# A change to a kernel

A Trainium2 kernel in raw Bass for eight cores. Each change is traced through the code before it is run; then its result is given, and at the end why.

## The inputs

From the reference program:

~~~python
D_MODEL = 1024
BATCH = 8
SEQ = 4096
DEPTH = 1
HEAD_DIM = 64
A_HEADS = D_MODEL // (2 * HEAD_DIM)
A_KV_HEADS = max(1, A_HEADS // 4)
A_WINDOW = 128
B_HEADS = D_MODEL // (2 * HEAD_DIM)
B_PATTERNS = ((128, 1), (512, 4), (2048, 16))
BLOCK = 128
ROPE_THETA = 10000.0
EPS = 1e-6
NEG = -1e30
A_WIDTH = A_HEADS * HEAD_DIM
A_KV_WIDTH = A_KV_HEADS * HEAD_DIM
B_WIDTH = B_HEADS * HEAD_DIM
MIX_WIDTH = A_WIDTH + B_WIDTH
IN_SPLITS = (A_WIDTH, A_KV_WIDTH, A_KV_WIDTH, A_WIDTH, B_WIDTH, B_WIDTH, B_WIDTH, B_WIDTH)
IN_WIDTH = sum(IN_SPLITS)
def setup_inputs(seed: int = 0) -> dict:
    key = jax.random.key(seed)
    ks = jax.random.split(key, 10)
    f32 = jnp.float32
    x = jax.random.normal(ks[0], (BATCH, SEQ, D_MODEL), f32)
    norm_gain = 1.0 + 0.1 * jax.random.normal(ks[1], (DEPTH, D_MODEL), f32)
    w_in = jax.random.normal(ks[2], (DEPTH, D_MODEL, IN_WIDTH), f32) * D_MODEL ** -0.5
    q_norm_a = 1.0 + 0.1 * jax.random.normal(ks[3], (DEPTH, HEAD_DIM), f32)
    k_norm_a = 1.0 + 0.1 * jax.random.normal(ks[4], (DEPTH, HEAD_DIM), f32)
    sinks_a = 0.5 * jax.random.normal(ks[5], (DEPTH, A_HEADS), f32)
    q_norm_b = 1.0 + 0.1 * jax.random.normal(ks[6], (DEPTH, HEAD_DIM), f32)
    k_norm_b = 1.0 + 0.1 * jax.random.normal(ks[7], (DEPTH, HEAD_DIM), f32)
    w_out = jax.random.normal(ks[8], (DEPTH, MIX_WIDTH, D_MODEL), f32) * MIX_WIDTH ** -0.5
    return {"x": x, "norm_gain": norm_gain, "w_in": w_in,
            "q_norm_a": q_norm_a, "k_norm_a": k_norm_a, "sinks_a": sinks_a,
            "q_norm_b": q_norm_b, "k_norm_b": k_norm_b, "w_out": w_out}
~~~

## The kernel

This version passes the check below. Parts that the changes do not touch are left out, as marked.

~~~python
import math
import numpy as np
import ml_dtypes
import concourse.bass as bass
import concourse.mybir as mybir
from collections import namedtuple
from contextlib import ExitStack
from concourse.bass_utils import run_bass_kernel_spmd
F32 = mybir.dt.float32
BF16 = mybir.dt.bfloat16
AF = mybir.ActivationFunctionType
ALU = mybir.AluOpType
S = 4096
D = 1024
E_IN = 3328
NCORES = 8
EPS = 1e-6
TB = 512
NTB = S // TB
NR, NA, NJJ = 4, 4, 32
C_QA, C_KA, C_VA, C_GA, C_QB, C_KB, C_VB, C_GB = 0, 512, 640, 768, 1280, 1792, 2304, 2816
QK = ([(C_QA + 128 * i, 0, "q", i) for i in range(4)] + [(C_KA, 1, "k", 0)]
      + [(C_QB + 128 * i, 2, "q", 4 + i) for i in range(4)]
      + [(C_KB + 128 * i, 3, "k", 1 + i) for i in range(4)])
NQK = len(QK)
GATE = [C_GA + 128 * i for i in range(4)] + [C_GB + 128 * i for i in range(4)]
WBLOCKS = [(0, 512), (512, 1024), (1280, 1792), (1792, 2304), (2304, 2816), (1024, 1280), (2816, 3328)]
def wblock(col):
    return next(i for i, (a, b) in enumerate(WBLOCKS) if a <= col < b)
V_AFTER = {2: 0, 5: 1, 8: 2, 12: 3}
GROUPS = []
for _n in range(NTB):
# ... lines 33 to 45 stand in the diff
    x = dt("x", [S, D], F32, "ExternalInput")
    w_in = dt("w_in", [D, E_IN], F32, "ExternalInput")
    w_out = dt("w_out", [D, D], F32, "ExternalInput")
    gain_pc = dt("gain_pc", [128, 8], F32, "ExternalInput")
    gvec = dt("gvec", [128, 4], F32, "ExternalInput")
    sinks_rep = dt("sinks_rep", [128, 4], F32, "ExternalInput")
# ... lines 52 to 80 stand in the diff
        w16 = sb("w16", [128, 8, E_IN], BF16)
        gain_sb = sb("gain_sb", [128, 8], F32)
# ... lines 83 to 89 stand in the diff
        junk16 = sb("junk16", [128, D], BF16)
        ss = sb("ss", [128, 32], F32)
        rstd = sb("rstd", [128, 32], F32)
        xsT = [sb(f"xsT{i}", [128, 8, TB], BF16) for i in range(2)]
        cosb = [sb(f"cosb{i}", [128, TB], F32) for i in range(2)]
        sinb = [sb(f"sinb{i}", [128, TB], F32) for i in range(2)]
        sq16 = [sb(f"sq16_{i}", [128, TB], BF16) for i in range(NCH)]
        qc16 = [sb(f"qc16_{i}", [128, TB], BF16) for i in range(NCH)]
        rinv = [sb(f"rinv{i}", [128, TB], F32) for i in range(NCH)]
        ta = [sb(f"ta{i}", [128, TB], F32) for i in range(NCH)]
        tb = [sb(f"tb{i}", [128, TB], F32) for i in range(NCH)]
        tc = [sb(f"tc{i}", [128, TB], F32) for i in range(NCH)]
# ... lines 102 to 118 stand in the diff
        s_g16, s_vb, s_va = sem("s_g16"), sem("s_vb"), sem("s_va")
        def chain(n, i):
            return n * NQK + i
        is_q = lambda k: QK[k % NQK][2] == "q"
        qs_of_slot = lambda k: sum(is_q(x) for x in range(k % NST, k + 1, NST))
        ks_upto = lambda k: sum(not is_q(x) for x in range(k + 1))
        def wait_o16_free(e, k):
            if k >= NST:
                if is_q(k - NST):
                    e.wait_ge(d_o16[k % NST], 16 * qs_of_slot(k - NST))
# ... lines 129 to 162 stand in the diff
                e.wait_ge(s_sq, k + 1)
                if k >= 2:
# ... lines 165 to 198 stand in the diff
                if k >= 1:
                    e.wait_ge(s_ss, k)
                e.activation(out=junk16[:], in_=xt[k % NXT][:], func=AF.Square, accum_out=ss[:, k:k + 1]).then_inc(s_ss, 1)
            def rms(k0, k1):
                e.wait_ge(s_ss, k1)
# ... lines 204 to 228 stand in the diff
                cs = k % NCH
                e.wait_ge(s_ms, k + 1)
                if k >= NCH:
                    e.wait_ge(s_o16, k - NCH + 1)
                e.activation(out=rinv[cs][:], in_=ms_ps[k % 2][:], func=AF.Ln, bias=EPS).then_inc(s_lnv, 1)
                e.wait_ge(s_lnv, k + 1)
                e.activation(out=rinv[cs][:], in_=rinv[cs][:], func=AF.Exp, scale=-0.5,
                             bias=(-math.log(8.0) if QK[i][2] == "q" else 0.0)).then_inc(s_rinv, 1)
            def gate(n, g, gi):
                s = gi % NST
# ... lines 239 to 273 stand in the diff
                    i = e.tensor_scalar(out=w16[:, dc, c0:c1_], in0=wst[h % NWS][:, x, 0:c1_ - c0],
                                        scalar1=gain_sb[:, dc:dc + 1], scalar2=None, op0=ALU.mult)
                i.then_inc(s_w, 1)
# ... lines 277 to 286 stand in the diff
                if i == 0:
# ... lines 288 to 297 stand in the diff
                e.wait_ge(s_rinv, k + 1)
                wait_o16_free(e, k)
                e.tensor_tensor(out=o16[k % NST][:], in0=tc[k % NCH][:], in1=rinv[k % NCH][:],
                                op=ALU.mult).then_inc(s_o16, 1)
            def copy_vb(n, g, j):
                k = n * 4 + j
# ... lines 304 to 338 stand in the diff
                c0, c1_ = WBLOCKS[h // 2]
                if h >= NWS:
                    e.wait_ge(s_w, h - NWS + 1)
                e.dma_start(out=wst[h % NWS][:, :, 0:c1_ - c0], in_=w_view[:, 4 * (h % 2):4 * (h % 2) + 4, c0:c1_]).then_inc(d_ws[h % NWS], 16)
            def add(k):
                cs = k % NCH
                e.wait_ge(s_ta, k + 1)
                e.wait_ge(s_tb, k + 1)
                if k >= NCH:
                    e.wait_ge(s_o16, k - NCH + 1)
                e.tensor_tensor(out=tc[cs][:], in0=ta[cs][:], in1=tb[cs][:], op=ALU.add).then_inc(s_tc, 1)
            def to_token_order(k):
                x = ks_upto(k) - 1
                e.wait_ge(s_o16, k + 1)
                if x >= NKP:
                    e.wait_ge(d_kp[x % NKP], 16 * (x // NKP))
                e.tensor_copy(out=kp16[x % NKP][:].rearrange("p (j a r) -> p r a j", a=NA, r=NR),
                              in_=o16[k % NST][:].rearrange("p (r a j) -> p r a j", a=NA, r=NR)).then_inc(s_kp, 1)
            e.wait_ge(d_xt[3], 64)
            for h in range(7):
                load_weights(h)
            weights_at = {3: (7, 8), 6: (9, 10), 9: (11, 12), 11: (13,)}
            for k in range(NTB * NQK):
                add(k)
# ... lines 363 to 376 stand in the diff
                for a in range(NA):
                    e.dma_start(out=xt[k % NXT][32 * a:32 * a + 32, :], in_=xv[k // 4][k % 4][a]).then_inc(d_xt[k % NXT], 16)
            def load_tables(n):
                if n >= 2:
                    e.wait_ge(s_tb, (n - 1) * NQK)
                e.dma_start(out=cosb[n % 2][:], in_=T["cosT"][:, n * TB:(n + 1) * TB]).then_inc(d_cs[n % 2], 16)
                e.dma_start(out=sinb[n % 2][:], in_=T["sinT"][:, n * TB:(n + 1) * TB]).then_inc(d_cs[n % 2], 16)
            def store_qk(n, i):
                k = chain(n, i)
                cols = slice(n * TB, (n + 1) * TB)
                if is_q(k):
                    e.wait_ge(s_o16, k + 1)
                    e.dma_start(out=T["QTs"][QK[i][3]][:, cols], in_=o16[k % NST][:]).then_inc(d_o16[k % NST], 16)
                else:
# ... lines 391 to 428 stand in the diff
                        store_gate(n, 7)
            nks = ks_upto(NTB * NQK - 1)
            for s in range(NST):
                e.wait_ge(d_o16[s], 16 * sum(is_q(x) for x in range(s, NTB * NQK, NST)))
                e.wait_ge(d_g16[s], 16 * (NTB * 8 // NST))
            for s in range(NKP):
# ... lines 435 to 440 stand in the diff
            block.vector(vector)
            block.gpsimd(gpsimd)
            block.sync(sync)
M_A1, M_B1, M_B4, M_B4F, M_B16, M_B16F = range(6)
NMASK = 6
LAG = 3
NWIN, NU = 2, 16
Job = namedtuple("Job", "u w c dil n r half mask col0 group first last")
Group = namedtuple("Group", "u w c kind n r last fin")
def make_jobs():
    jobs, groups = [], []
    for u in range(NU):
        w, c = u // 8, u % 8
        plans = []
        if c >= 4:
            for r in range(NR):
                plans.append(("res", 0, r, [(16, 0, r, h, M_B16, 0) for h in range(2)] if w else [(16, 0, r, 0, M_B16F, 0)]))
        for n in range(4 * w, 4 * w + 4):
# ... lines 459 to 462 left out
            plans.append(("tok", n, 0, work))
        for kind, n, r, work in plans:
            for i, (dil, jn, jr, half, mask, col0) in enumerate(work):
                jobs.append(Job(u, w, c, dil, jn, jr, half, mask, col0, len(groups), i == 0, i == len(work) - 1))
            fin = sum(g.kind == "tok" for g in groups)
            groups.append(Group(u, w, c, kind, n, r, len(jobs) - 1, fin))
# ... lines 469 to 472 left out
NFIN = sum(g.kind == "tok" for g in GROUPS_OUT)
UEND = [1 + max(k for k, j in enumerate(JOBS) if j.u == u) for u in range(NU)]
FEND = [4 * (u + 1) for u in range(NU)]
def attend(nc, sem, sems, T):
    with ExitStack() as c2:
        sb = lambda n, s, d: c2.enter_context(nc.sbuf_tensor(n, s, d))
        ps = lambda n, s, d: c2.enter_context(nc.psum_tensor(n, s, d))
        NP, W = 6, S // NWIN
# ... lines 481 to 483 left out
        Qc = [sb(f"Qc{i}", [128, W], BF16) for i in range(2)]
        Kc = [sb(f"Kc{i}", [128, S], BF16) for i in range(2)]
        Gc = [sb(f"Gc{i}", [128, W], BF16) for i in range(2)]
# ... lines 487 to 490 left out
        acc = [sb(f"acc{i}", [128, 2, W], F32) for i in range(2)]
        tot = [sb(f"tot{i}", [128, 2, TB], F32) for i in range(2)]
        Rt = [sb(f"Rt{i}", [128, TB], F32) for i in range(2)]
        M1 = [sb(f"M1_{i}", [128, TB], F32) for i in range(2)]
        Mx = [sb(f"Mx{i}", [128, TB], BF16) for i in range(2)]
        st_ps = [ps(f"st_ps{i}", [128, 2, 512], F32) for i in range(2)]
        ol_ps = [ps(f"ol_ps{i}", [128, 2, 512], F32) for i in range(2)]
        d_c2 = sem("d_c2")
        d_q, d_k, d_g, d_mx = sems("d_q", 2), sems("d_k", 2), sems("d_g", 2), sems("d_mx", 2)
        d_v1, d_v4, d_v16 = sems("d_v1", 2), sems("d_v4", 2), sems("d_v16", 2)
        s_sink, s_ones = sem("s_sink"), sem("s_ones")
        s_st, s_exp, s_mask, s_pv = sem("s_st"), sem("s_exp"), sem("s_mask"), sem("s_pv")
        s_read = sem("s_read")
        s_ln, s_rec, s_m1, s_mg = sem("s_ln"), sem("s_rec"), sem("s_m1"), sem("s_mg")
# ... lines 505 to 513 left out
        def tensor(e):
            def scores(k):
                J = JOBS[k]
                sl, st = J.u % 2, st_ps[k % 2]
                if k == 0 or JOBS[k - 1].u != J.u:
                    e.wait_ge(d_k[sl], 16 * sum(2 if v % 8 < 4 else 1 for v in range(sl, J.u + 1, 2)))
                    e.wait_ge(d_q[sl], 16 * (J.u // 2 + 1))
                if k >= 2:
                    e.wait_ge(s_exp, k - 1)
                tokens = lambda t: t.rearrange("p (n q j) -> p n q j", q=16, j=NJJ)
                quarter = lambda t: t.rearrange("p (n r i) -> p n r i", r=NR, i=128)
                def qk(t0, queries, col, width):
                    for h in range(2):
                        p = slice(64 * h, 64 * h + 64)
                        i = e.matmul(st[:, h, col:col + width], lhsT=Kc[sl][p, t0:t0 + 127 * J.dil + 1:J.dil],
                                     rhs=queries(Qc[sl][p, :]), start=True, stop=True)
                    return i
                nq = J.n - 4 * J.w
                if J.dil == 1:
                    def run(kb, qb, m, col):
                        return qk(TB * J.n + 128 * kb, lambda t: tokens(t)[:, nq, :, 8 * qb:8 * (qb + m)], col, 128 * m)
# ... lines 535 to 539 left out
                elif J.dil == 4:
                    def res(n, r, col):
                        return qk(TB * n + r, lambda t: quarter(t)[:, nq, r, :], col, 128)
                    if J.mask == M_B4F:
                        for r in range(NR):
# ... lines 545 to 549 left out
                else:
                    def res16(w, a, col):
                        return qk(W * w + 4 * a + J.r, lambda t: tokens(t)[:, :, 4 * J.r + a, :], col, 128)
                    if J.mask == M_B16F:
                        for a in range(NA):
# ... lines 555 to 560 left out
            def values(k):
                J = JOBS[k]
                sl, pb, ol = J.u % 2, Pb[k % NP], ol_ps[J.group % 2]
                first_of_unit = k == 0 or JOBS[k - 1].u != J.u
                e.wait_ge(s_mask, k + 1)
                if J.dil == 16 and first_of_unit:
                    e.wait_ge(d_v16[sl], 256 * sum(v % 8 >= 4 for v in range(sl, J.u + 1, 2)))
                if J.dil == 1 and J.half == 0 and J.n == 4 * J.w:
                    e.wait_ge(d_v1[sl], 16 * (J.u // 2 + 1))
                if J.dil == 4 and J.half == 0 and J.n == 4 * J.w:
                    e.wait_ge(d_v4[sl], 64 * sum(v % 8 >= 4 for v in range(sl, J.u + 1, 2)))
# ... lines 572 to 609 left out
                else:
                    def res16(w, a, col):
                        tile = heads(V16[sl][:, 4 * a + J.r, w, :])
                        return pv(tile, col, 128,
                                  lambda t: t.rearrange("p (n a j) -> p n a j", a=NA, j=NJJ)[:, :, a, :])
                    if J.mask == M_B16F:
                        for a in range(NA):
# ... lines 617 to 629 left out
        def scalar(e):
# ... lines 631 to 633 left out
            def exponentials(k):
                J = JOBS[k]
# ... lines 636 to 639 left out
            def reciprocal(g):
                G = GROUPS_OUT[g]
# ... lines 642 to 653 left out
            for k in range(NJ + LAG + 2):
# ... lines 655 to 657 left out
                if g is not None and GROUPS_OUT[g].kind == "tok" and GROUPS_OUT[g].c >= 4:
# ... lines 659 to 662 left out
        def vector(e):
            def mask(k):
                J = JOBS[k]
# ... lines 666 to 668 left out
                e.tensor_tensor(out=Pb[k % NP][:, :, J.col0:], in0=Pb[k % NP][:, :, J.col0:],
                                in1=mask_sb[:, J.mask, :, J.col0:], op=ALU.mult).then_inc(s_mask, 1)
            def keep_residues(g):
                G = GROUPS_OUT[g]
# ... lines 673 to 675 left out
                dst = acc[G.u % 2][:].rearrange("p t (n r i) -> p t n r i", r=NR, i=128)[:, :, :, G.r, :]
                src = ol_ps[g % 2][:].rearrange("p t (n i) -> p t n i", i=128)
                e.tensor_copy(out=dst, in_=src).then_inc(s_read, 1)
            def add_residues(g):
                G = GROUPS_OUT[g]
# ... lines 681 to 685 left out
                e.tensor_tensor(out=tot[f % 2][:], in0=ol_ps[g % 2][:], in1=acc[G.u % 2][:, :, TB * nq:TB * nq + TB],
                                op=ALU.add).then_inc(s_read, 1)
            def divide(g):
                G = GROUPS_OUT[g]
# ... lines 690 to 694 left out
                e.tensor_tensor(out=M1[f % 2][:], in0=num, in1=Rt[f % 2][:], op=ALU.mult).then_inc(s_m1, 1)
            for k in range(NJ + LAG + 3):
# ... lines 697 to 699 left out
                if g is not None and GROUPS_OUT[g].kind == "tok" and GROUPS_OUT[g].c >= 4:
# ... lines 701 to 705 left out
                if g is not None and GROUPS_OUT[g].kind == "res":
                    keep_residues(g)
                elif g is not None and GROUPS_OUT[g].c >= 4:
                    add_residues(g)
        def gpsimd(e):
            e.memset(ones_sb[:], 1.0).then_inc(s_ones, 1)
            for G in GROUPS_OUT:
                if G.kind == "res":
                    continue
                f, b, nq = G.fin, G.fin % 2, G.n - 4 * G.w
                e.wait_ge(s_m1, f + 1)
                e.wait_ge(d_g[G.u % 2], 16 * (G.u // 2 + 1))
                if f >= 2:
                    e.wait_ge(d_mx[b], 16 * (f // 2))
                e.tensor_tensor(out=Mx[b][:], in0=M1[b][:], in1=Gc[G.u % 2][:, TB * nq:TB * nq + TB], op=ALU.mult).then_inc(s_mg, 1)
                e.wait_ge(s_mg, f + 1)
                e.dma_start(out=T["MTs"][G.c][:, TB * G.n:TB * G.n + TB], in_=Mx[b][:]).then_inc(d_mx[b], 16)
# ... lines 723 to 728 stand in the diff
                w, c, sl = u // 8, u % 8, u % 2
                if u >= 2:
                    e.wait_ge(s_st, UEND[u - 2])
                k0 = 0 if w == 0 or c >= 4 else W - TB
                ks = slice(k0, W * (w + 1))
                if c < 4:
                    src = T["KTs"][0][64 * (c // 2):64 * (c // 2) + 64, ks]
                    e.dma_start(out=Kc[sl][0:64, ks], in_=src).then_inc(d_k[sl], 16)
                    e.dma_start(out=Kc[sl][64:128, ks], in_=src).then_inc(d_k[sl], 16)
                else:
                    e.dma_start(out=Kc[sl][:, ks], in_=T["KTs"][c - 3][:, ks]).then_inc(d_k[sl], 16)
                e.dma_start(out=Qc[sl][:], in_=T["QTs"][c][:, W * w:W * w + W]).then_inc(d_q[sl], 16)
            def load_values(u):
                w, c, sl = u // 8, u % 8, u % 2
                m = 0 if c < 4 else c - 3
                if u >= 2:
# ... lines 745 to 758 stand in the diff
                if u >= 2:
                    e.wait_ge(s_mg, FEND[u - 2])
                e.dma_start(out=Gc[u % 2][:], in_=T["GTs"][u % 8][:, W * (u // 8):W * (u // 8) + W]).then_inc(d_g[u % 2], 16)
            for u in range(NU):
                load_keys_and_queries(u)
                load_values(u)
                load_gates(u)
        with nc.Block() as block:
            block.tensor(tensor)
# ... lines 768 to 771 left out
def output(nc, sem, sems, T, wo16, d_wo):
    with ExitStack() as c3:
        sb = lambda n, s, d: c3.enter_context(nc.sbuf_tensor(n, s, d))
        NX, NT = 4, 4 * NTB
        mt = [sb(f"mt{i}", [128, 8, TB], BF16) for i in range(2)]
        x3 = [sb(f"x3_{i}", [128, D], F32) for i in range(NX)]
        o3 = [sb(f"o3_{i}", [128, D], F32) for i in range(NX)]
        op_ps = [c3.enter_context(nc.psum_tensor(f"op_ps{i}", [128, D], F32)) for i in range(3)]
        d_mt, d_x3, d_o3 = sems("d_mt", 2), sems("d_x3", NX), sems("d_o3", NX)
        s_op, s_o3 = sem("s_op"), sem("s_o3")
        def tensor(e):
            e.wait_ge(d_wo, 16)
            for k in range(NT):
# ... lines 785 to 788 left out
                for half in range(2):
                    for cc in range(8):
                        i = e.matmul(pb[:, 512 * half:512 * half + 512], lhsT=mt[n % 2][:, cc, j * 128:(j + 1) * 128],
                                     rhs=wo16[:, cc, 512 * half:512 * half + 512], start=(cc == 0), stop=(cc == 7))
# ... lines 793 to 800 left out
        def scalar(e):
            ov = T["out"].rearrange("(n j a r) d -> n r a j d", j=NJJ, a=NA, r=NR)
            for k in range(NT):
                e.wait_ge(s_o3, k + 1)
                for a in range(NA):
# ... lines 806 to 808 left out
        def sync(e):
            xv = T["x"].rearrange("(n j a r) d -> n r a j d", j=NJJ, a=NA, r=NR)
            mt_view = T["MTs"].rearrange("c p t -> p c t")
            def load_mt(n):
                if n >= 2:
                    e.wait_ge(s_op, 4 * (n - 1))
                e.dma_start(out=mt[n % 2][:], in_=mt_view[:, :, n * TB:(n + 1) * TB]).then_inc(d_mt[n % 2], 16)
            def load_x(k):
                if k >= NX:
                    e.wait_ge(s_o3, k - NX + 1)
                for a in range(NA):
                    e.dma_start(out=x3[k % NX][32 * a:32 * a + 32, :], in_=xv[k // 4][k % 4][a]).then_inc(d_x3[k % NX], 16)
            load_mt(0)
            for k in range(NX):
                load_x(k)
            for n in range(NTB):
                if n + 1 < NTB:
                    load_mt(n + 1)
                for j in range(4):
                    k = n * 4 + j
                    if k + NX < NT:
                        load_x(k + NX)
# ... lines 831 to 836 left out
def token_order():
    n, r, a, j = np.meshgrid(np.arange(NTB), np.arange(NR), np.arange(NA), np.arange(NJJ), indexing="ij")
    return (TB * n + 16 * j + 4 * a + r).reshape(-1)
def _consts():
    half = 32
    inv = (np.float32(10000.0) ** (-np.arange(half, dtype=np.float32) / np.float32(half))).astype(np.float32)
    pos = token_order().astype(np.float32)
    ang = (pos[:, None] * inv[None, :]).astype(np.float32)
    cos = np.cos(ang.astype(np.float64)).astype(np.float32)
    sin = np.sin(ang.astype(np.float64)).astype(np.float32)
    idx = np.arange(128) % 32
    cosT = np.ascontiguousarray(cos[:, idx].T)
    sinT = np.ascontiguousarray(sin[:, idx].T)
    bf = ml_dtypes.bfloat16
    tok = token_order().reshape(NTB, NR * NA, NJJ)
    runs = lambda n, b, m=1: tok[n, :, 8 * b:8 * (b + m)].reshape(-1)
    keys = lambda t0, dil=1: t0 + dil * np.arange(128)
    def seen(k, q, dil, reach):
        d = q[None, :] - k[:, None]
        return ((d >= 0) & (d <= reach * dil) & (d % dil == 0)).astype(np.float32)
    def row(reach):
        return np.concatenate([seen(keys(384), runs(1, 0), 1, reach), seen(keys(512), runs(1, 0, 2), 1, reach),
                               seen(keys(640), runs(1, 1), 1, reach)], axis=1)
    q4, q16 = tok[1].reshape(NR, -1)[0], tok[4:8, 0].reshape(-1)
    prev4, diag4 = seen(keys(0, 4), q4, 4, 128), seen(keys(512, 4), q4, 4, 128)
    prev16, diag16 = seen(keys(0, 16), q16, 16, 128), seen(keys(2048, 16), q16, 16, 128)
    tiles = {M_A1: row(127), M_B1: row(128), M_B4: np.concatenate([prev4, diag4] * 2, axis=1),
# ... lines 864 to 870 stand in the diff
    for do in range(128):
        h, d = do // 64, do % 64
        if d < 32:
            rmat[h * 64 + d + 32, do] = -1.0
# ... lines 875 to 881 stand in the diff
        _NC_CACHE["nc"] = build_nc()
    nc = _NC_CACHE["nc"]
    cst = _consts()
    f32 = lambda a: np.ascontiguousarray(np.asarray(a, dtype=np.float32))
    gain_pc = np.ascontiguousarray(f32(norm_gain).reshape(8, 128).T)
    gvec = np.stack([np.tile(f32(q_norm_a).reshape(64), 2), np.tile(f32(k_norm_a).reshape(64), 2),
                     np.tile(f32(q_norm_b).reshape(64), 2), np.tile(f32(k_norm_b).reshape(64), 2)], axis=1)
    sinks_rep = np.ascontiguousarray(np.repeat(f32(sinks_a).reshape(4, 2).T, 64, axis=0))
    common = dict(w_in=f32(w_in).reshape(D, E_IN), w_out=f32(w_out).reshape(D, D), gain_pc=gain_pc,
                  gvec=np.ascontiguousarray(gvec), sinks_rep=sinks_rep, **cst)
    in_maps = [dict(x=np.ascontiguousarray(x[i]), **common) for i in range(NCORES)]
    res = run_bass_kernel_spmd(nc, in_maps, core_ids=list(range(NCORES)))
    return np.stack([np.asarray(r["out"], dtype=np.float32) for r in res.results], axis=0)
~~~

## The check

Each version is built for the chip and then run in the instruction-level simulator with its race detector on. The run must end, and the outputs must be finite and agree with the reference within bounds. A version can fail by a data race, a semaphore race, a deadlock, NaN or inf, wrong values, a read of memory that it has not written, or a refusal by the build. The simulator fills memory that was never written with NaN and refuses most reads of bytes that still belong to an earlier tile. The race detector takes semaphore waits and drains, with what follows from them, as order. Queue order serves between TensorE's matmuls and transposes, except in the row-tile case below; on another engine it does not order a compute instruction's write after an earlier compute instruction's read, whatever the distance. It also counts as data races, when nothing orders them, two engines on one PSUM bank and 32-partition quadrant, reads included; two matmuls from different row tiles of one tiling mode into one bank and quadrant; and two Pool instructions in which different Q7 cores both read or both write the same 16 partitions, the cores being counted from each operand's start partition. A wait on an engine's compute instruction covers its earlier compute instructions. Most reads of SBUF or PSUM bytes last written under another tensor's name are refused, padding included.

## Change 1, to the kernel above

~~~diff
--- before.py
+++ after.py
@@ -33,13 +33,13 @@
     for _i in range(NQK):
         GROUPS.append((_n, "qk", _i))
         if _n and _i in V_AFTER:
-            GROUPS += [(_n, "vb", V_AFTER[_i]), (_n, "va", V_AFTER[_i])]
+            GROUPS.append((_n, "vb", V_AFTER[_i]))
     if _n == 0:
-        for _j in range(4):
-            GROUPS += [(_n, "vb", _j), (_n, "va", _j)]
+        GROUPS += [(_n, "vb", _j) for _j in range(4)]
+    GROUPS.append((_n, "va", 0))
     GROUPS += [(_n, "gate", _i) for _i in range(8)]
 NG = len(GROUPS) // NTB
-LAST_V = [0] + [3] * (NTB - 1)
+PJ_GROUPS = [_g for _g in GROUPS if _g[1] != "va"]
 def build_nc():
     nc = bass.Bass("TRN2", target_bir_lowering=False)
     dt = lambda name, shape, dtype, kind: nc.dram_tensor(name, shape, dtype, kind=kind).ap()
@@ -52,29 +52,28 @@
     cosT = dt("cosT", [128, S], F32, "ExternalInput")
     sinT = dt("sinT", [128, S], F32, "ExternalInput")
     masks = dt("masks", [NMASK, 128, 2, 512], BF16, "ExternalInput")
-    ident = dt("ident", [128, 128], BF16, "ExternalInput")
     bones = dt("bones", [128, 128], BF16, "ExternalInput")
     rmat = dt("rmat", [128, 128], BF16, "ExternalInput")
     out = dt("out", [S, D], F32, "ExternalOutput")
     QTs = dt("QTs", [8, 128, S], BF16, "Internal")
     KTs = dt("KTs", [5, 128, S], BF16, "Internal")
     GTs = dt("GTs", [8, 128, S], BF16, "Internal")
-    Vs = dt("Vs", [S, 5, 128], BF16, "Internal")
+    VAs = dt("VAs", [S, 128], BF16, "Internal")
+    VBs = dt("VBs", [S, 4, 128], BF16, "Internal")
     MTs = dt("MTs", [8, 128, S], BF16, "Internal")
     with ExitStack() as ctx:
         sem = lambda n: ctx.enter_context(nc.semaphore(n))
         sems = lambda n, k: [sem(f"{n}{i}") for i in range(k)]
-        ident_sb = ctx.enter_context(nc.sbuf_tensor("ident_sb", [128, 128], BF16))
         wo16 = ctx.enter_context(nc.sbuf_tensor("wo16", [128, 8, D], BF16))
         d_wo, d_const = sem("d_wo"), sem("d_const")
         project(nc, sem, sems, dict(x=x, w_in=w_in, w_out=w_out, gain_pc=gain_pc, gvec=gvec, cosT=cosT, sinT=sinT,
-                                    ident=ident, bones=bones, rmat=rmat, QTs=QTs, KTs=KTs, GTs=GTs, Vs=Vs),
-                ident_sb, wo16, d_wo, d_const)
+                                    bones=bones, rmat=rmat, QTs=QTs, KTs=KTs, GTs=GTs, VAs=VAs, VBs=VBs),
+                wo16, d_wo, d_const)
         attend(nc, sem, sems, dict(masks=masks, sinks_rep=sinks_rep, QTs=QTs, KTs=KTs, GTs=GTs,
-                                   Vs=Vs, MTs=MTs))
+                                   VAs=VAs, VBs=VBs, MTs=MTs))
         output(nc, sem, sems, dict(x=x, MTs=MTs, out=out), wo16, d_wo)
     return nc
-def project(nc, sem, sems, T, ident_sb, wo16, d_wo, d_const):
+def project(nc, sem, sems, T, wo16, d_wo, d_const):
     with ExitStack() as c1:
         sb = lambda n, s, d: c1.enter_context(nc.sbuf_tensor(n, s, d))
         ps = lambda n, s, d: c1.enter_context(nc.psum_tensor(n, s, d))
@@ -83,7 +82,7 @@
         gv = sb("gv", [128, 4], F32)
         bones_sb = sb("bones_sb", [128, 128], BF16)
         rmat_sb = sb("rmat_sb", [128, 128], BF16)
-        NXT, NCH, NST, NPJ, NWS, NKP = 4, 4, 4, 3, 3, 2
+        NXT, NCH, NST, NPJ, NWS, NKP = 4, 5, 4, 4, 3, 2
         wst = [sb(f"wst{i}", [128, 4, 512], F32) for i in range(NWS)]
         xt = [sb(f"xt{i}", [128, D], F32) for i in range(NXT)]
         xs16 = [sb(f"xs16_{i}", [128, D], BF16) for i in range(4)]
@@ -102,17 +101,18 @@
         o16 = [sb(f"o16_{i}", [128, TB], BF16) for i in range(NST)]
         kp16 = [sb(f"kp16_{i}", [128, TB], BF16) for i in range(NKP)]
         g16 = [sb(f"g16_{i}", [128, TB], BF16) for i in range(NST)]
-        vst = [sb(f"vst{i}", [128, 5, 128], BF16) for i in range(2)]
-        tr_ps = ps("tr_ps", [128, 8, 128], BF16)
+        vst = [sb(f"vst{i}", [128, 4, 128], BF16) for i in range(2)]
+        vast = sb("vast", [128, 4, 128], BF16)
         pj_ps = [ps(f"pj_ps{i}", [128, TB], F32) for i in range(NPJ)]
         ms_ps = [ps(f"ms_ps{i}", [128, TB], F32) for i in range(2)]
-        rot_ps = [ps(f"rot_ps{i}", [128, TB], F32) for i in range(2)]
+        rot_ps = ps("rot_ps", [128, TB], F32)
+        va_ps = ps("va_ps", [128, 4, 128], F32)
         d_ws = sems("d_ws", NWS)
         d_xt, d_cs = sems("d_xt", NXT), sems("d_cs", 2)
         d_o16, d_kp, d_g16, d_vst = sems("d_o16", NST), sems("d_kp", NKP), sems("d_g16", NST), sems("d_vst", 2)
+        d_vast, d_xsT = sem("d_vast"), sems("d_xsT", 2)
         s_w = sem("s_w")
         s_ss, s_ln, s_rs, s_xs16 = sem("s_ss"), sem("s_lnss"), sem("s_rstd"), sem("s_xs16")
-        s_tr, s_xsT = sem("s_tr"), sem("s_xsT")
         s_pj, s_ms, s_rot = sem("s_pj"), sem("s_ms"), sem("s_rot")
         s_sq, s_qc, s_lnv, s_rinv = sem("s_sq"), sem("s_qc"), sem("s_lnv"), sem("s_rinv")
         s_ta, s_tb, s_tc, s_o16, s_kp = sem("s_ta"), sem("s_tb"), sem("s_tc"), sem("s_o16"), sem("s_kp")
@@ -129,34 +129,28 @@
                 else:
                     e.wait_ge(s_kp, ks_upto(k - NST))
         def wait_pj_free(e, g):
-            if g < NPJ:
+            x = PJ_GROUPS.index(GROUPS[g])
+            if x < NPJ:
                 return
-            n, kind, i = GROUPS[g - NPJ]
+            n, kind, i = PJ_GROUPS[x - NPJ]
             if kind == "qk":
                 e.wait_ge(s_ta, chain(n, i) + 1)
             elif kind == "vb":
                 e.wait_ge(s_vb, n * 4 + i + 1)
-            elif kind == "va":
-                e.wait_ge(s_va, n * 4 + i + 1)
             else:
                 e.wait_ge(s_g16, n * 8 + i + 1)
+        def pj(g):
+            return pj_ps[PJ_GROUPS.index(GROUPS[g]) % NPJ]
+        def wait_xsT(e, n):
+            e.wait_ge(d_xsT[n % 2], 64 * (n // 2 + 1))
         def tensor(e):
-            def transposes(k):
-                e.wait_ge(s_xs16, k + 1)
-                if k == 0:
-                    e.wait_ge(d_const, 5 * 16)
-                if k >= 1:
-                    e.wait_ge(s_xsT, k)
-                for c in range(8):
-                    i = e.transpose(out=tr_ps[:, c, :], in_=xs16[k % 4][:, c * 128:(c + 1) * 128], identity=ident_sb[:])
-                i.then_inc(s_tr, 1)
             def project_fm(n, g, col):
                 wait_pj_free(e, g)
-                e.wait_ge(s_xsT, 4 * n + 4)
+                wait_xsT(e, n)
                 if n == 0:
                     e.wait_ge(s_w, 2 * wblock(col) + 2)
                 for dc in range(8):
-                    i = e.matmul(pj_ps[g % NPJ][:], lhsT=w16[:, dc, col:col + 128], rhs=xsT[n % 2][:, dc, :],
+                    i = e.matmul(pj(g)[:], lhsT=w16[:, dc, col:col + 128], rhs=xsT[n % 2][:, dc, :],
                                  start=(dc == 0), stop=(dc == 7))
                 i.then_inc(s_pj, 1)
             def norm_and_rotate(k):
@@ -165,34 +159,36 @@
                     e.wait_ge(s_lnv, k - 1)
                 e.matmul(ms_ps[k % 2][:], lhsT=bones_sb[:], rhs=sq16[k % NCH][:], start=True, stop=True).then_inc(s_ms, 1)
                 e.wait_ge(s_qc, k + 1)
-                if k >= 2:
-                    e.wait_ge(s_tb, k - 1)
-                e.matmul(rot_ps[k % 2][:], lhsT=rmat_sb[:], rhs=qc16[k % NCH][:], start=True, stop=True).then_inc(s_rot, 1)
-            def project_v(n, g, j, col, w):
+                if k >= 1:
+                    e.wait_ge(s_tb, k)
+                e.matmul(rot_ps[:], lhsT=rmat_sb[:], rhs=qc16[k % NCH][:], start=True, stop=True).then_inc(s_rot, 1)
+            def project_vb(n, g, j):
                 wait_pj_free(e, g)
                 if n == 0:
-                    e.wait_ge(s_w, 2 * wblock(col) + 2)
+                    e.wait_ge(s_w, 2 * wblock(C_VB) + 2)
                 for dc in range(8):
-                    i = e.matmul(pj_ps[g % NPJ][:, 0:w], lhsT=xsT[n % 2][:, dc, j * 128:(j + 1) * 128],
-                                 rhs=w16[:, dc, col:col + w], start=(dc == 0), stop=(dc == 7))
+                    i = e.matmul(pj(g)[:], lhsT=xsT[n % 2][:, dc, j * 128:(j + 1) * 128], rhs=w16[:, dc, C_VB:C_VB + 512],
+                                 start=(dc == 0), stop=(dc == 7))
                 i.then_inc(s_pj, 1)
-            for j in range(4):
-                transposes(j)
+            def project_va(n):
+                if n >= 1:
+                    e.wait_ge(s_va, n)
+                for j in range(4):
+                    for dc in range(8):
+                        i = e.matmul(va_ps[:, j, :], lhsT=xsT[n % 2][:, dc, j * 128:(j + 1) * 128],
+                                     rhs=w16[:, dc, C_VA:C_VA + 128], start=(dc == 0), stop=(dc == 7))
+                i.then_inc(s_pj, 1)
             for g, (n, kind, i) in enumerate(GROUPS):
                 if kind == "qk":
                     project_fm(n, g, QK[i][0])
-                    if i >= 1:
-                        norm_and_rotate(chain(n, i - 1))
                 elif kind == "vb":
-                    project_v(n, g, i, C_VB, 512)
+                    project_vb(n, g, i)
                 elif kind == "va":
-                    project_v(n, g, i, C_VA, 128)
-                    if i == LAST_V[n]:
-                        norm_and_rotate(chain(n, NQK - 1))
+                    project_va(n)
                 else:
                     project_fm(n, g, GATE[i])
-                    if n + 1 < NTB and i < 4:
-                        transposes(4 * (n + 1) + i)
+                if g and GROUPS[g - 1][1] == "qk":
+                    norm_and_rotate(chain(n, GROUPS[g - 1][2]))
         def scalar(e):
             def squares(k):
                 e.wait_ge(d_xt[k % NXT], 64 * (k // NXT + 1))
@@ -204,25 +200,19 @@
                 e.activation(out=rstd[:, k0:k1], in_=ss[:, k0:k1], func=AF.Ln, scale=1.0 / D, bias=EPS).then_inc(s_ln, k1 - k0)
                 e.wait_ge(s_ln, k1)
                 e.activation(out=rstd[:, k0:k1], in_=rstd[:, k0:k1], func=AF.Exp, scale=-0.5).then_inc(s_rs, k1 - k0)
-            def evict_xT(k):
-                e.wait_ge(s_tr, k + 1)
-                n, j = k // 4, k % 4
-                if n >= 2 and j == 0:
-                    e.wait_ge(s_pj, (n - 1) * NG)
-                e.activation(out=xsT[n % 2][:, :, j * 128:(j + 1) * 128], in_=tr_ps[:], func=AF.Copy).then_inc(s_xsT, 1)
             def square_and_copy(n, g, i):
                 k = chain(n, i)
                 cs = k % NCH
                 e.wait_ge(s_pj, g + 1)
                 if k == 0:
-                    e.wait_ge(d_const, 5 * 16)
+                    e.wait_ge(d_const, 4 * 16)
                 if k >= NCH:
                     e.wait_ge(s_ms, k - NCH + 1)
-                e.activation(out=sq16[cs][:], in_=pj_ps[g % NPJ][:], func=AF.Square).then_inc(s_sq, 1)
+                e.activation(out=sq16[cs][:], in_=pj(g)[:], func=AF.Square).then_inc(s_sq, 1)
                 if k >= NCH:
                     e.wait_ge(s_rot, k - NCH + 1)
                 gc = QK[i][1]
-                e.activation(out=qc16[cs][:], in_=pj_ps[g % NPJ][:], func=AF.Identity,
+                e.activation(out=qc16[cs][:], in_=pj(g)[:], func=AF.Identity,
                              scale=gv[:, gc:gc + 1]).then_inc(s_qc, 1)
             def inverse_norm(n, i):
                 k = chain(n, i)
@@ -239,35 +229,31 @@
                 e.wait_ge(s_pj, g + 1)
                 if n * 8 + gi >= NST:
                     e.wait_ge(d_g16[s], 16 * ((n * 8 + gi) // NST))
-                e.activation(out=g16[s][:], in_=pj_ps[g % NPJ][:], func=AF.Silu).then_inc(s_g16, 1)
+                e.activation(out=g16[s][:], in_=pj(g)[:], func=AF.Silu).then_inc(s_g16, 1)
             for j in range(4):
                 squares(j)
                 rms(j, j + 1)
-            for j in range(4):
-                evict_xT(j)
             for j in range(4, 8):
                 squares(j)
             for g, (n, kind, i) in enumerate(GROUPS):
                 if kind == "qk":
                     if i == 0 and n + 1 < NTB:
                         rms(4 * (n + 1), 4 * (n + 2))
-                    square_and_copy(n, g, i)
                     if i >= 2:
                         inverse_norm(n, i - 2)
+                    square_and_copy(n, g, i)
                 elif kind == "gate":
                     if i == 0:
                         inverse_norm(n, NQK - 2)
                         inverse_norm(n, NQK - 1)
                     gate(n, g, i)
-                    if n + 1 < NTB and i < 4:
-                        evict_xT(4 * (n + 1) + i)
                     if n + 2 < NTB and i >= 4:
                         squares(4 * (n + 2) + i - 4)
         def vector(e):
             def scale_weights(h):
                 c0, c1_ = WBLOCKS[h // 2]
                 if h == 0:
-                    e.wait_ge(d_const, 5 * 16)
+                    e.wait_ge(d_const, 4 * 16)
                 e.wait_ge(d_ws[h % NWS], 16 * (h // NWS + 1))
                 for x in range(4):
                     dc = 4 * (h % 2) + x
@@ -277,10 +263,10 @@
             def scale_x(k):
                 e.wait_ge(s_rs, k + 1)
                 if k >= 4:
-                    e.wait_ge(s_tr, k - 3)
+                    e.wait_ge(d_xsT[(k // 4 - 1) % 2], 64 * ((k // 4 - 1) // 2 + 1))
                 e.tensor_scalar(out=xs16[k % 4][:], in0=xt[k % NXT][:], scalar1=rstd[:, k:k + 1], scalar2=None,
                                 op0=ALU.mult).then_inc(s_xs16, 1)
-            def rotate(n, g, i):
+            def rotate_cos(n, g, i):
                 k = chain(n, i)
                 cs, gc = k % NCH, QK[i][1]
                 e.wait_ge(s_qc, k + 1)
@@ -288,10 +274,14 @@
                     e.wait_ge(d_cs[n % 2], 32 * (n // 2 + 1))
                 if k >= NCH:
                     e.wait_ge(s_tc, k - NCH + 1)
-                e.scalar_tensor_tensor(out=ta[cs][:], in0=pj_ps[g % NPJ][:], scalar=gv[:, gc:gc + 1], in1=cosb[n % 2][:],
+                e.scalar_tensor_tensor(out=ta[cs][:], in0=pj(g)[:], scalar=gv[:, gc:gc + 1], in1=cosb[n % 2][:],
                                        op0=ALU.mult, op1=ALU.mult).then_inc(s_ta, 1)
+            def rotate_sin(n, i):
+                k = chain(n, i)
                 e.wait_ge(s_rot, k + 1)
-                e.tensor_tensor(out=tb[cs][:], in0=rot_ps[k % 2][:], in1=sinb[n % 2][:], op=ALU.mult).then_inc(s_tb, 1)
+                if k >= NCH:
+                    e.wait_ge(s_tc, k - NCH + 1)
+                e.tensor_tensor(out=tb[k % NCH][:], in0=rot_ps[:], in1=sinb[n % 2][:], op=ALU.mult).then_inc(s_tb, 1)
             def normalise(n, i):
                 k = chain(n, i)
                 e.wait_ge(s_tc, k + 1)
@@ -304,35 +294,37 @@
                 e.wait_ge(s_pj, g + 1)
                 if k >= 2:
                     e.wait_ge(d_vst[k % 2], 16 * (k // 2))
-                e.tensor_copy(out=vst[k % 2][:, 1:5, :], in_=pj_ps[g % NPJ][:].rearrange("p (m e) -> p m e", m=4)).then_inc(s_vb, 1)
-            def copy_va(n, g, j):
+                e.tensor_copy(out=vst[k % 2][:], in_=pj(g)[:].rearrange("p (m e) -> p m e", m=4)).then_inc(s_vb, 1)
+            def copy_va(n, g):
                 e.wait_ge(s_pj, g + 1)
-                e.tensor_copy(out=vst[j % 2][:, 0, :], in_=pj_ps[g % NPJ][:, 0:128]).then_inc(s_va, 1)
+                if n >= 1:
+                    e.wait_ge(d_vast, 16 * n)
+                e.tensor_copy(out=vast[:], in_=va_ps[:]).then_inc(s_va, 1)
             for j in range(4):
                 scale_x(j)
             for h in range(4):
                 scale_weights(h)
-            weights_at = {3: (4, 5), 6: (6, 7), 9: (8, 9), 11: (10, 11, 12, 13)}
+            weights_at = {3: (4, 5), 6: (6, 7), 9: (8, 9), 11: (10,), 12: (11, 12, 13)}
             for g, (n, kind, i) in enumerate(GROUPS):
+                after_chunk = g and GROUPS[g - 1][1] == "qk"
+                if kind == "vb":
+                    copy_vb(n, g, i)
+                if after_chunk:
+                    rotate_sin(n, GROUPS[g - 1][2])
                 if kind == "qk":
-                    if i < NQK - 1:
-                        rotate(n, g, i)
-                    if i >= 2:
-                        normalise(n, i - 2)
+                    rotate_cos(n, g, i)
+                    if i >= 3:
+                        normalise(n, i - 3)
                     if n == 0:
                         for h in weights_at.get(i, ()):
                             scale_weights(h)
                     if n + 1 < NTB and i in (1, 3, 5, 7):
                         scale_x(4 * (n + 1) + i // 2)
-                elif kind == "vb":
-                    copy_vb(n, g, i)
                 elif kind == "va":
-                    copy_va(n, g, i)
-                    if i == LAST_V[n]:
-                        rotate(n, GROUPS.index((n, "qk", NQK - 1)), NQK - 1)
-                        normalise(n, NQK - 2)
-                elif i == 0:
-                    normalise(n, NQK - 1)
+                    copy_va(n, g)
+                elif kind == "gate" and i == 0:
+                    for x in range(NQK - 3, NQK):
+                        normalise(n, x)
         def gpsimd(e):
             w_view = T["w_in"].rearrange("(c p) e -> p c e", p=128)
             def load_weights(h):
@@ -363,14 +355,15 @@
                 for h in weights_at.get(k, ()):
                     load_weights(h)
                 i = k % NQK
-                for x in range(k - 3, k + 1) if i == NQK - 1 else (k - 3,):
-                    if i >= 3 and not is_q(x):
+                for x in range(k - 4, k + 1) if i == NQK - 1 else (k - 4,):
+                    if i >= 4 and not is_q(x):
                         to_token_order(x)
                 if k == NQK:
                     e.dma_start(out=wo16[:], in_=T["w_out"].rearrange("(c p) e -> p c e", p=128)).then_inc(d_wo, 16)
         def sync(e):
             xv = T["x"].rearrange("(n j a r) d -> n r a j d", j=NJJ, a=NA, r=NR)
-            vv = T["Vs"].rearrange("(n j a r) m e -> n r a j m e", j=NJJ, a=NA, r=NR)
+            vbv = T["VBs"].rearrange("(n j a r) m e -> n r a j m e", j=NJJ, a=NA, r=NR)
+            vav = T["VAs"].rearrange("(n j a r) e -> n a j r e", j=NJJ, a=NA, r=NR)
             def load_x(k):
                 if k >= NXT:
                     e.wait_ge(s_xs16, k - NXT + 1)
@@ -391,38 +384,49 @@
                     x = ks_upto(k) - 1
                     e.wait_ge(s_kp, x + 1)
                     e.dma_start(out=T["KTs"][QK[i][3]][:, cols], in_=kp16[x % NKP][:]).then_inc(d_kp[x % NKP], 16)
-            def store_v(n, j):
+            def store_vb(n, j):
                 k = n * 4 + j
                 e.wait_ge(s_vb, k + 1)
-                e.wait_ge(s_va, k + 1)
-                e.dma_start(out=vv[n][j], in_=vst[k % 2][:]).then_inc(d_vst[k % 2], 16)
+                e.dma_start(out=vbv[n][j], in_=vst[k % 2][:]).then_inc(d_vst[k % 2], 16)
+            def store_va(n):
+                e.wait_ge(s_va, n + 1)
+                e.dma_start(out=vav[n], in_=vast[:]).then_inc(d_vast, 16)
+            def turn_x(k):
+                n, j = k // 4, k % 4
+                e.wait_ge(s_xs16, k + 1)
+                if n >= 2 and j == 0:
+                    e.wait_ge(s_pj, (n - 1) * NG)
+                e.dma_start_transpose(out=xsT[n % 2][:, :, j * 128:(j + 1) * 128], in_=xs16[k % 4][:]).then_inc(d_xsT[n % 2], 16)
             def store_gate(n, gi):
                 s = gi % NST
                 e.wait_ge(s_g16, n * 8 + gi + 1)
                 e.dma_start(out=T["GTs"][gi][:, n * TB:(n + 1) * TB], in_=g16[s][:]).then_inc(d_g16[s], 16)
             for k in range(4):
                 load_x(k)
-            for dst, src in ((ident_sb, "ident"), (gain_sb, "gain_pc"), (gv, "gvec"), (bones_sb, "bones"), (rmat_sb, "rmat")):
+            for dst, src in ((gain_sb, "gain_pc"), (gv, "gvec"), (bones_sb, "bones"), (rmat_sb, "rmat")):
                 e.dma_start(out=dst[:], in_=T[src]).then_inc(d_const, 16)
             load_tables(0)
-            for k in range(4, 8):
-                load_x(k)
+            for k in range(4):
+                turn_x(k)
+                load_x(4 + k)
             for n, kind, i in GROUPS:
                 if kind == "qk":
                     if i == 0 and n + 1 < NTB:
                         load_tables(n + 1)
-                    if i >= 4:
-                        store_qk(n, i - 4)
-                    if n + 2 < NTB and i in (3, 5, 7, 9):
-                        load_x(4 * (n + 2) + (i - 3) // 2)
+                    if i >= 5:
+                        store_qk(n, i - 5)
+                    if n + 1 < NTB and i in (3, 5, 7, 9):
+                        turn_x(4 * (n + 1) + (i - 3) // 2)
+                        if n + 2 < NTB:
+                            load_x(4 * (n + 2) + (i - 3) // 2)
+                elif kind == "vb":
+                    store_vb(n, i)
                 elif kind == "va":
-                    store_v(n, i)
+                    store_va(n)
                 elif kind == "gate":
                     if i == 0:
-                        for x in range(NQK - 4, NQK - 1):
+                        for x in range(NQK - 5, NQK):
                             store_qk(n, x)
-                    if i == 1:
-                        store_qk(n, NQK - 1)
                     if i >= 1:
                         store_gate(n, i - 1)
                     if i == 7:
@@ -435,6 +439,7 @@
                 e.wait_ge(d_kp[s], 16 * ((nks - s + NKP - 1) // NKP))
             for s in range(2):
                 e.wait_ge(d_vst[s], 16 * NTB * 2)
+            e.wait_ge(d_vast, 16 * NTB)
         with nc.Block() as block:
             block.tensor(tensor)
             block.scalar(scalar)
@@ -723,6 +728,7 @@
             for b in range(2):
                 e.wait_ge(d_mx[b], 16 * (NFIN // 2))
         def sync(e):
+            v_rows = lambda m: T["VBs"][:, m - 1, :] if m else T["VAs"]
             e.dma_start(out=mask_sb[:], in_=T["masks"].rearrange("m p h f -> p m h f")).then_inc(d_c2, 16)
             e.dma_start(out=sinkb[:], in_=T["sinks_rep"]).then_inc(d_c2, 16)
             def load_keys_and_queries(u):
@@ -745,14 +751,14 @@
                     e.wait_ge(s_pv, UEND[u - 2])
                 t1, n1 = (W * w - 128, 17) if w else (0, 16)
                 if c >= 4:
-                    keys = T["Vs"][0:W * (w + 1), m, :].rearrange("(b i r) e -> r i b e", i=128, r=16)
+                    keys = v_rows(m)[0:W * (w + 1), :].rearrange("(b i r) e -> r i b e", i=128, r=16)
                     for r in range(16):
                         e.dma_start(out=V16[sl][:, r, 0:w + 1, :], in_=keys[r]).then_inc(d_v16[sl], 16)
                 e.dma_start(out=V1[sl][:, 17 - n1:, :],
-                            in_=T["Vs"][t1:W * (w + 1), m, :].rearrange("(b i) e -> i b e", i=128)).then_inc(d_v1[sl], 16)
+                            in_=v_rows(m)[t1:W * (w + 1), :].rearrange("(b i) e -> i b e", i=128)).then_inc(d_v1[sl], 16)
                 if c >= 4:
                     t4, n4 = (W - TB, 5) if w else (0, 4)
-                    keys = T["Vs"][t4:W * (w + 1), m, :].rearrange("(b i r) e -> r i b e", i=128, r=4)
+                    keys = v_rows(m)[t4:W * (w + 1), :].rearrange("(b i r) e -> r i b e", i=128, r=4)
                     for r in range(4):
                         e.dma_start(out=V4[sl][:, r, 5 - n4:, :], in_=keys[r]).then_inc(d_v4[sl], 16)
             def load_gates(u):
@@ -864,7 +870,6 @@
              M_B4F: np.concatenate([diag4] * 4, axis=1), M_B16: np.concatenate([prev16, diag16] * 2, axis=1),
              M_B16F: np.concatenate([diag16] * 4, axis=1)}
     masks = np.stack([np.stack([tiles[i], tiles[i]], axis=1) for i in range(NMASK)]).astype(bf)
-    ident = np.eye(128, dtype=np.float32).astype(bf)
     head = np.arange(128) // 64
     bones = ((head[:, None] == head[None, :]).astype(np.float32) / 64.0).astype(bf)
     rmat = np.zeros((128, 128), np.float32)
@@ -875,7 +880,7 @@
         else:
             rmat[h * 64 + d - 32, do] = 1.0
     rmat = rmat.astype(bf)
-    return dict(cosT=cosT, sinT=sinT, masks=masks, ident=ident, bones=bones, rmat=rmat)
+    return dict(cosT=cosT, sinT=sinT, masks=masks, bones=bones, rmat=rmat)
 def kernel(x, norm_gain, w_in, q_norm_a, k_norm_a, sinks_a, q_norm_b, k_norm_b, w_out):
     x = np.asarray(x, dtype=np.float32)
     if "nc" not in _NC_CACHE:
~~~

### Trace

1. Hunks in order.
- GROUPS: one `va` group per block, after the `vb` groups; `PJ_GROUPS` omits it; `LAST_V` goes.
- `build_nc`: `ident` goes; DRAM `Vs` becomes `VAs [S,128]` and `VBs [S,4,128]`.
- Pools: `NCH` 4→5, `NPJ` 3→4; `vst` [128,4,128], new `vast`; `tr_ps` goes, `rot_ps` single, `va_ps` new; sems `d_vast`, `d_xsT`; `s_tr`, `s_xsT` go.
- tensor: PE transposes removed, `project_va` added, `norm_and_rotate` follows the next group.
- scalar: `evict_xT` removed, `inverse_norm` before `square_and_copy`, `d_const` 4*16.
- vector: `rotate` split in two, `normalise` lags 3, weights at 11 and 12.
- gpsimd: `to_token_order` lags 4. sync: `turn_x`, `store_va`, stores lag 5.
- attend: `v_rows(m)`. Host: `ident` dropped.

2. Counts. A block is 13 qk + 4 vb + 1 va + 8 gate = 26, and block 0 has the same, so `NG` = 26. Every group raises `s_pj` once, `project_va` only on its last matmul, so `e.wait_ge(s_pj, g + 1)` still matches the index in GROUPS.

3. PSUM. `pj_ps` 4 banks, `ms_ps` 2, `rot_ps` 1, `va_ps` 4*128*4 = 2048 bytes, 1: eight of eight. In `va_ps`, each `start` clears the written bits of the whole bank, as the Trainium skill's PSUM page says, but not the data. The j loop is outside dc, so group j is complete before j+1 starts, and nothing adds to a finished column.

4. SBUF in `project`, bytes per partition: `wo16` 16384, `w16` 53248, `wst` 24576, `xt` 16384, `xs16` 8192, `junk16` 2048, `xsT` 16384, `cosb`+`sinb` 8192, `sq16`+`qc16` 10240, `rinv`/`ta`/`tb`/`tc` 5*4*2048 = 40960, `o16` 4096, `kp16` 2048, `g16` 4096, `vst` 2048, `vast` 1024, small ones 32+16+256+256+128+128 = 816. Sum 210736. The skill's SBUF page gives about 208 KiB = 212992. It fits, with about 2,100 bytes left.

5. Is `turn_x` legal? Issued from SP, 2-byte dtype, 128 partitions, SBUF destination at offsets of j*256 bytes, hence 32-byte aligned: each condition of the skill's DMA transpose section holds. All transposes come from SP, so no second stream exists. The output is `[128, 8, 128]` from `[128, 1024]`; the needed reading is out[p,c,t] = in[t,128c+p], the natural one for 128-column tiles. The skill does not say how the call treats the three-dimensional output; this stays a residual doubt.

6. Is `xs16`/`xsT` ordered? Read after write: `e.wait_ge(s_xs16, k + 1)`. Overwriting `xs16`: `scale_x(4)` waits `d_xsT[0]` ≥ 64, `scale_x(8)` `d_xsT[1]` ≥ 64, `scale_x(28)` `d_xsT[0]` (block 6) ≥ 256; all four transposes of the block. `xsT` overwrite: block 2 waits `s_pj` ≥ 26, block 7 ≥ 156, the end of blocks 0 to 5; j = 1..3 sit behind that wait on the SP queue. Reads: `wait_xsT` wants 64, 64, 128, ...; vb and va come later on PE in the same block. Can block n+2 increments meet a block n wait? Its first `turn_x` waits `s_xs16` of block n+2, after vector's waits for block n, and `s_pj` past PE's. Only full sums are awaited.

7. The dropped waits. PE no longer waits `d_const`, yet reads `bones_sb` and `rmat_sb`; it waits `s_sq`, and ACT waited `d_const` ≥ 64 (four loads: gain, gvec, bones, rmat) before that square. Closed transitively.

8. `rot_ps` single. `norm_and_rotate(k)` waits `s_tb` ≥ k, so `rotate_sin(k-1)` has read it. `rotate_sin` waits `s_rot`. At block 1, k = 13 waits 13. `pj`: `rotate_cos` waits `s_qc`, and PE waits `s_ta`, so ACT and DVE do not share the bank at once. `ms_ps` still waits `s_lnv` ≥ k-1.

9. Five chain slots. `ta`: `rotate_cos` waits `s_tc` ≥ k-4, so add(k-5) is done; `tb` the same; `tc`: `s_o16` ≥ k-4; `rinv` the same; `sq16`, `qc16`: `s_ms`, `s_rot` ≥ k-4. All through `NCH`. `rotate_sin` uses tables awaited by `rotate_cos` at i = 0; `load_tables` waits `s_tb` for the former user.

10. Deadlock, middle trip. At qk i, ACT `inverse_norm(i-2)` needs the `s_ms` matmul of PE's `norm_and_rotate(i-2)`, issued after the group that follows chunk i-2; the `rot_ps` matmul behind it needs `rotate_sin(i-3)`, vector's group after i-3. No backward edge. Vector's `normalise(i-3)` needs add(i-3), whose `rotate_sin` ran by the start of i-2's slot, and the rinv from ACT's i-1. Slot release: normalise(8) needs `s_kp` of chunk 4; gpsimd runs `to_token_order(4)` after add(8), which needs normalise(4), at vector i = 7. Closed.

11. Block tail. Vector at gate 0 runs normalise 10, 11, 12; slots of 6, 7, 8. Sync stores 6 at i = 11, 7 at 12, 8 first at gate 0, after `store_va`, whose copy precedes vector's gate 0. gpsimd at i = 12 turns 9 to 12 with two `kp16`; chunk 11 needs 9 stored, which sync does next. It advances.

12. Block 0 weights. Vector i = 12 scales 11, 12, 13. Load 13 comes after gpsimd's add(11), which needs `rotate_sin(11)`: done at the head of vector's i = 12, before the scaling. It waits `s_w` ≥ 11, met by h = 10 at i = 11. Load 12 waits `s_w` ≥ 10, met at i = 9. Load 10 follows add(6) with `s_w` ≥ 8, met at i = 6. PE's vb wants 10, the last gates 14. `project_va` needs block 1, `s_w` ≥ 4, already awaited for `C_KA`. Start: `turn_x(k)` needs only `scale_x(k)`, and `load_x(4+k)` the same value. Closed.

13. V path. `copy_va` waits `s_pj` and `d_vast` ≥ 16n; PE waits `s_va` ≥ n. `va_ps[:, j]` holds residue r = j, partitions (a j); `vav[n]` is a, j, r, e with r and e contiguous, 512 elements per partition, matching `vast`. `v_rows(0)` reads `VAs`, m ≥ 1 reads `VBs[:, m-1]`, as `vst` column m-1 was stored. Both are fully written, and sync's final `d_vst` and `d_vast` waits cover them.

14. Forecast. No fault appears on any schedule followed. The riskiest new access is the transpose into `xsT`, closed by `e.wait_ge(s_pj, (n - 1) * NG)` before it and `wait_xsT` after it; what remains is its three-dimensional form and the thin SBUF margin. A pass is expected.

Verdict before the run: it passes the check (chance of passing: 77 in 100).

### Result

The version passed the check. It also gave the right result on a Trainium2 chip.

## Why change 1 passed

A near version deadlocked:

~~~text
DeadlockException: Deadlock detected!
simulate(): machine quiescent with 5 timeline(s) still parked — deadlock:
  Core 0: DVE waits for PL, PL waits for DVE.
  Core 0: DVE is stuck at I-4454 (EventSemaphore, just before kernel.py:260): d_ws1 (Sem103) is 64 and must be >= 80. PL I-5662 (DMACopy, kernel.py:334) would add 16, but comes 4 instructions after I-5658, where PL is stuck.
  Core 0: PL is stuck at I-5658 (EventSemaphore, just before kernel.py:341): s_tb (Sem139) is 11 and must be >= 12. DVE I-4461 (TensorTensor, kernel.py:284) would add 1, but comes 7 instructions after I-4454, where DVE is stuck; 92 more instructions would add to it.
[cut]
~~~

From that version to this one:

~~~diff
--- before.py
+++ after.py
@@ -305,5 +305,5 @@
             for h in range(4):
                 scale_weights(h)
-            weights_at = {3: (4, 5), 6: (6, 7), 9: (8, 9), 11: (10, 11, 12, 13)}
+            weights_at = {3: (4, 5), 6: (6, 7), 9: (8, 9), 11: (10,), 12: (11, 12, 13)}
             for g, (n, kind, i) in enumerate(GROUPS):
                 after_chunk = g and GROUPS[g - 1][1] == "qk"
~~~

The place where this could most easily break is block 0's ring between vector and gpsimd over `wst` and the chain. Gpsimd issues loads (11, 12) after `add(9)`, (13,) after `add(11)`. `add(11)` waits `s_tb` ≥ 12, and that twelfth increment is `rotate_sin(11)`, which this change moves to the head of vector's next group, i = 12. So vector must not ask for half 13 before i = 12.

`weights_at = {3: (4, 5), 6: (6, 7), 9: (8, 9), 11: (10,), 12: (11, 12, 13)}` keeps that: at i = 11 only half 10 is scaled. At i = 12 `rotate_sin(11)` comes first, then 11, 12 and 13.

The near version scaled 10, 11, 12, 13 at i = 11. Half 13 lies in slot 13 % 3 = 1 and is its fifth load (1, 4, 7, 10, 13), so `scale_weights(13)` waits `d_ws1` ≥ 80. The message shows 64. Pool was parked on `s_tb` 11 of 12, before the load that would add 16, and vector's twelfth `s_tb` increment stood 7 instructions behind its own wait. The rule comes from the code and the message: an engine parked on a wait cannot reach its later increments.

In the kernel before the change, `rotate` held both halves, so `s_tb` reached 12 before the weights at i = 11.

The trace in hindsight. The forecast was right. Step 12 decided it: load 13 follows `add(11)`, which needs `rotate_sin(11)`, "done at the head of vector's i = 12, before the scaling". Its counts recount correctly: load 13 needs `s_w` ≥ 11, load 12 ≥ 10, load 10 ≥ 8. Step 4's sum, 210736 against about 208 KiB, recounts too, with about 2,100 left.

On step 10: on `s_o16`, `add(8)` itself waits only for ≥ 4, which is normalise(3); the wait for normalise(4), `s_o16` ≥ 5, is `to_token_order(4)`'s, though `add(8)` also needs normalise(4) through `s_tb` ≥ 9, since `rotate_sin(8)` comes behind it on vector. The ring closes either way. Step 5 left open how `dma_start_transpose` treats a three-dimensional output; the right result in the simulator and on the chip settles that for this shape. The build also settles the thin SBUF margin of step 4.

To carry over. When a change moves an engine's increment one loop trip later, check every wait which that engine issues in between: none may depend, through another engine's queue, on the increment that was moved.
